# Modulated token mixing with pooling, followed by a top-4 mixture of experts

A Trainium2 kernel in raw Bass, and a series of changes to it. Each change is traced through the code, then its result is given.

The kernel runs phases that compute modulation vectors, mix tiles of up to 128 tokens and route each token to 4 of 32 experts, run the experts, and combine their outputs. In `experts`, each engine walks the same list of up to 65 items, all but SP with `per_class`, which calls `body(i, False)` for 128 rows or `body(i, True)` for 128 rows and a tail of 32. Pool gathers rows and scatters results, the PE transposes and multiplies into PSUM, ScalarE and VectorE split operands into high and low parts and apply the activation, and SP reloads weights. There the order between engines comes from explicit semaphores, and the counts awaited are functions of the item index, so an engine that skips tail work in an item adds the missing increments itself.

## The inputs

The reference program's inputs, by name, type and shape:

~~~text
x_prompt: float32 [1, 1024, 1024]
x_sample: float32 [8, 4, 1024]
state_hgrn: float32 [1, 8, 4, 128, 128]
state_pool: float32 [1, 8, 15, 512]
c_prompt: float32 [1, 1024]
c_sample: float32 [8, 1024]
w_ada: float32 [1, 1024, 6144]
b_ada: float32 [1, 6144]
norm1: float32 [1, 1024]
norm2: float32 [1, 1024]
w_in: float32 [1, 1024, 2560]
lower_bounds: float32 [2, 512]
hgrn_norm: float32 [1, 4, 128]
w_pool: float32 [1, 4, 128, 128]
pool_scale: float32 [1, 512]
w_out: float32 [1, 1024, 1024]
w_router: float32 [1, 1024, 32]
b_router: float32 [1, 32]
w_gu: float32 [1, 32, 1024, 2048]
b_gu: float32 [1, 32, 2048]
w_down: float32 [1, 32, 1024, 1024]
b_down: float32 [1, 32, 1024]
final_norm: float32 [1024]
~~~

## The kernel

This version passes the check below. Parts that the changes do not touch are left out, as marked.

~~~python
from contextlib import ExitStack
import concourse.bass as bass
from concourse import mybir
F32 = mybir.dt.float32
F32R = mybir.dt.float32r
I32 = mybir.dt.int32
U32 = mybir.dt.uint32
ALU = mybir.AluOpType
ACT = mybir.ActivationFunctionType
AX = mybir.AxisListType.X
P = 128
D = 1024
KT = D // P
H = 4
HW = H * P
D_IN = 4 * HW + HW
WINDOWS = (2, 4, 8, 16)
HIST = max(WINDOWS) - 1
NTOK = 1024
NB, TS = 8, 4
NS = NB * TS
TILES = NTOK // P
NT = NTOK + NS
NC = 1 + NB
MODS = 6
SH1, SC1, G1, SH2, SC2, G2 = range(MODS)
E = 32
TOPK = 4
FF = 1024
FT = FF // P
LIMIT = 7.0
ALPHA = 1.702
EPS = 1e-6
ITEM = P
TAIL = 32
REGION = -(-NT // ITEM) * ITEM
SLOTS = E * REGION
ITEMS = E + NT * TOPK // ITEM
IDLE = 2
BLOCKS = (1, 2, 4, 8, 16, 32, 64)
BLOCKS_S = (1, 2)
class Signals(dict):
    def __init__(self, nc, phase):
        super().__init__()
        self.nc, self.phase = nc, phase
    def __missing__(self, name):
        self[name] = self.nc.alloc_semaphore(f"{self.phase}_{name}")
        return self[name]
    def clear(self):
        self.nc.clear_and_free_semaphores(list(self.values()))
        self.nc.all_engine_barrier()
def first_tile(t):
    return isinstance(t, int) and t == 0
def modulation(nc, a, scratch):
    NP = MODS * D // 512
    BUF = 3
    s = Signals(nc, "ada")
    with ExitStack() as ctx:
        def sb(name, shape, dt=F32):
            return ctx.enter_context(nc.sbuf_tensor(name, shape, dt))
# ... lines 61 to 68 left out
        pt = ctx.enter_context(nc.psum_tensor("pt", [P, 512], F32))
        pm = [ctx.enter_context(nc.psum_tensor(f"pm{j}", [P, 512], F32)) for j in range(BUF)]
# ... lines 71 to 73 left out
        def _(sp):
            sp.dma_start(c9[0:1, :], a["c_prompt"]).then_inc(s["c_in"], 16)
            sp.dma_start(c9[1:NC, :], a["c_sample"]).then_inc(s["c_in"], 16)
            with sp.Fori(0, NP // BUF) as i:
                for j in range(BUF):
                    sp.wait_ge(s[f"w_free{j}"], i + 1)
                    sp.wait_ge(s[f"mod_free{j}"], i + 1)
                    cols = bass.ds((i * BUF + j) * 512, 512)
                    sp.dma_start(wada[j][:, :, :], w_view[:, :, cols]).then_inc(s[f"w_in{j}"], 16)
                    sp.dma_start(bada[j][:, :], a["b_ada"][0:1, cols].broadcast_to([NC, 512])).then_inc(s[f"b_in{j}"], 16)
        @block.gpsimd
        def _(pool):
            pool.memset(ident[:, :], 0.0).then_inc(s["ident0"], 1)
            pool.wait_ge(s["ident0"], 1)
            pool.affine_select(out=ident[:, :], in_=ident[:, :], compare_op=ALU.not_equal, fill=1.0,
                               base=0, pattern=[[-1, P]], channel_multiplier=1).then_inc(s["ident"], 1)
            pool.memset(blank[:, :, 0], 0)
            pool.iota(blank[:, :, 1], [[1, SLOTS // P]], base=NT * TOPK, channel_multiplier=SLOTS // P).then_inc(s["blank"], 1)
            pool.wait_ge(s["blank"], 1)
            pool.dma_start(scratch["slots"].rearrange("(p n) c -> p n c", p=P), blank[:, :, :]).then_inc(s["list_out"], 16)
            pool.wait_ge(s["list_out"], 16)
# ... lines 95 to 113 left out
        def _(act):
            act.wait_ge(s["c_in"], 32)
            act.activation(sig[:, :], c9[:, :], ACT.Sigmoid).then_inc(s["c_sig"], 1)
            with act.Fori(0, NP // BUF) as i:
                for j in range(BUF):
                    act.wait_ge(s[f"mod{j}"], i + 1)
                    act.dma_start(scratch["mod"][:, bass.ds((i * BUF + j) * 512, 512)], modt[j][:, :]).then_inc(s[f"mod_out{j}"], 16)
            for j in range(BUF):
                act.wait_ge(s[f"mod_out{j}"], 16 * (NP // BUF) + 16)
# ... lines 123 to 139 left out
def mixing(nc, a, scratch, out, keep):
    s = Signals(nc, "mix")
    with ExitStack() as ctx:
        def sb(name, shape, dt=F32):
            return ctx.enter_context(nc.sbuf_tensor(name, shape, dt))
# ... lines 145 to 177 left out
        A = sb("A", [P, HW])
        S = sb("S", [P, HW])
# ... lines 180 to 208 left out
        pA, pB, pQ, pF, pV, pI, pG, pW = (ctx.enter_context(nc.psum_tensor(n, [P, 512], F32))
                                          for n in ("pA", "pB", "pQ", "pF", "pV", "pI", "pG", "pW"))
        flat_in = w_in[:, :, :].rearrange("p k n -> p (k n)")
        NBH = NB * H
# ... lines 213 to 243 left out
            def store(t):
                sp.wait_ge(s["x1"], t + 1)
                sp.dma_start(scratch["x1"][bass.ds(t * P, P), :], x[:, :]).then_inc(s["x1_out"], 16)
                sp.wait_ge(s["h2"], 2 * t + 2)
                sp.dma_start(scratch["h2"][bass.ds(t * P, P), :], h[:, :]).then_inc(s["h2_out"], 16)
                sp.wait_ge(s["x1_out"], t * 16 + 16)
                sp.sem_inc(s["met"], 1)
# ... lines 251 to 281 left out
        def pe_route(pe, t, T):
            done = t + 1
            pe.wait_ge(s["chosen"], done)
            pe.matmul(pB[0:T, 0:E], tri[0:T, 0:T], chosen[0:T, :], start=True, stop=True)
            pe.matmul(pB[:, E:2 * E], ones[0:T, :], chosen[0:T, :], start=True, stop=True).then_inc(s["rank_mm"], 1)
        def pe_tile(pe, t, T, G, blocks, sample):
            done = t + 1
            def pooling():
                pe.wait_ge(s["w_pool"], 16)
                pe.wait_ge(s["pool_d"], done)
                for m in range(H):
                    last = pe.matmul(pV[:, m * T:(m + 1) * T], w_pool[:, m, :], pw1[:, m * T:(m + 1) * T], start=True, stop=True)
                last.then_inc(s["pool_mm"], 1)
# ... lines 295 to 413 left out
        LV = len(BLOCKS) + 1
# ... lines 415 to 430 left out
        def act_norm(act, src, T, col, done, tag):
            act.activation(junk[0:T, :], src, ACT.Square,
                           accum_out=ss[0:T, col:col + 1]).then_inc(s["ss" + tag], 1)
            act.wait_ge(s["ss" + tag], done)
            act.activation(rs[0:T, col:col + 1], ss[0:T, col:col + 1], ACT.Sqrt, scale=1.0 / D, bias=eps[0:T, :]).then_inc(s["root" + tag], 1)
        def act_route(act, t, T):
            done = t + 1
            act.wait_ge(s["nmax"], done)
            act.activation(sm[0:T, 1:5], top[0:T, 0:TOPK], ACT.Exp, bias=sm[0:T, 0:1], accum_out=sm[0:T, 5:6]).then_inc(s["etop"], 1)
        def act_tile(act, t, T, G, blocks, sample):
            done = t + 1
            n = H * T
            def decays():
                act.wait_ge(s["f"], done)
                act.activation(lf[:, 0:n], f[:, 0:n], ACT.Ln).then_inc(s["lf"], 1)
                act.wait_ge(s["b"], done)
                act.activation(eb[:, 0:n], b[:, 0:n], ACT.Exp).then_inc(s["eb"], 1)
                act.wait_ge(s["dk"], done)
                act.activation(dk[:, 0:n], dk[:, 0:n], ACT.Exp).then_inc(s["ek"], 1)
            def gates():
                act.wait_ge(s["g_mm"], done)
                act.activation(gs[0:T, :], pG[0:T, :], ACT.Sigmoid).then_inc(s["sgg"], 1)
            act.wait_ge(s["x_in"], 16 * done if isinstance(t, int) else t * 16 + 16)
            act_norm(act, x[0:T, :], T, 0, done, "1")
            act.wait_ge(s["hT_ps"], 2 * t + 1)
# ... lines 456 to 461 left out
            act.activation(sgq[:, 0:n], pQ[:, 0:n], ACT.Sigmoid).then_inc(s["sgq"], 1)
            if not sample:
                decays()
            act.wait_ge(s["v_mm"], done)
            if not sample:
                act.wait_ge(s["carried"], done)
                act.activation(vx[:, :, HIST:HIST + T], pV[:, 0:n].rearrange("p (h t) -> p h t", h=H), ACT.Copy).then_inc(s["vx"], 1)
# ... lines 469 to 489 left out
            act.activation(kT[0:T, :], pW[0:T, :], ACT.Copy).then_inc(s["kT"], 1)
            if not sample:
                gates()
            act.wait_ge(s["o_mm"], done)
# ... lines 494 to 520 left out
        def halves(ap, B):
            w = ap.rearrange("p (j two c) -> p j two c", two=2, c=B)
            return w[:, :, 0, :], w[:, :, 1, :], w[:, :, 0, B - 1:B]
        def dve_norm(dve, T, c, n, tag, done):
            dve.wait_ge(s["root" + tag], done)
            dve.reciprocal(rs[0:T, c:c + n], rs[0:T, c:c + n]).then_inc(s["r" + tag], 1)
        def dve_route(dve, t, T):
# ... lines 528 to 530 left out
            dve.wait_ge(s["lg"], done)
            dve.sem_inc(s["met"], 1)
            dve.max(top[0:T, :], lg[0:T, :]).then_inc(s["top"], 1)
            dve.wait_ge(s["top"], done)
# ... lines 535 to 540 left out
            dve.wait_ge(s["rsum"], done)
            pr = probs[0:T, bass.ds(t, 1), :] if not isinstance(t, int) else probs[0:T, t:t + 1, :]
            dve.tensor_scalar(sm[0:T, 8:12], sm[0:T, 1:5], sm[0:T, 6:7], None, ALU.mult).then_inc(s["prob"], 1)
            dve.wait_ge(s["topf"], done)
# ... lines 545 to 551 left out
            dve.tensor_reduce(chosen[0:T, :], hot[0:T, :].rearrange("p (c e) -> p e c", c=TOPK), AX, ALU.add).then_inc(s["chosen"], 1)
            pd = pdense[0:T, bass.ds(t, 1), :] if not isinstance(t, int) else pdense[0:T, t:t + 1, :]
            dve.tensor_reduce(pos[0:T, :], hotp[0:T, :].rearrange("p (c e) -> p e c", c=TOPK), AX, ALU.add).then_inc(s["pd"], 1)
            dve.wait_ge(s["pd"], done)
# ... lines 556 to 566 left out
            dve.wait_ge(s["slotc_free"], done)
            en = entries[:, bass.ds(t, 1)] if not isinstance(t, int) else entries[:, t:t + 1]
            dve.tensor_copy(entry[:, :, :].rearrange("p c w -> p (c w)"), en.rearrange("p o c w -> p (o c w)"))
            dve.tensor_copy(slotc[0:T, :], slotf[0:T, :]).then_inc(s["slotc"], 1)
        def dve_tile(dve, t, T, G, blocks, sample):
            done = t + 1
            n = H * T
            def gates():
                dve.wait_ge(s["sgg"], done)
                dve.tensor_tensor(gs[0:T, :], gs[0:T, :], pG[0:T, :], ALU.mult).then_inc(s["gs"], 1)
            dve_norm(dve, T, 0, 1, "1", done)
            dve.wait_ge(s["r1"], done)
            if not sample:
                dve.wait_ge(s["h2_out"], t * 16 + 16)
            for half in range(2):
# ... lines 582 to 586 left out
            dve.tensor_copy(hT[:, 4 * T:8 * T], pB[:, 0:4 * T]).then_inc(s["hT_hi"], 1)
            if not first_tile(t):
                dve_route(dve, t - 1, P)
            dve.wait_ge(s["sgf"], done)
# ... lines 591 to 595 left out
            dve.wait_ge(s["lf"], done)
            rmask = reset_s if sample else reset
            dve.tensor_tensor_scan(b[:, 0:n], rmask[:, 0:n], lf[:, 0:n], 0.0, ALU.mult, ALU.add).then_inc(s["b"], 1)
            dve.wait_ge(s["b"], done)
# ... lines 600 to 604 left out
            def take(i):
                dve.wait_ge(s["lvl_mm"], base + i + 1)
                if i:
                    dve.wait_ge(s["lvl"], base + i)
                dve.sem_inc(s["met"], 1)
                mask = ident if i == 0 else masks[i - 1]
                dve.copy_predicated(A[0:T, 0:n].rearrange("p (h t) -> p h t", h=H),
                                    mask[0:T, 0:T].bitcast(I32).unsqueeze(1).broadcast_to([T, H, T]),
                                    (pQ if i == 0 else lvl_ps[i % 2])[0:T, 0:n].rearrange("p (h t) -> p h t", h=H)).then_inc(s["lvl"], 1)
            for i, B in enumerate(blocks):
                if i >= 2:
# ... lines 616 to 625 left out
            take(len(blocks))
            if not sample:
                gates()
                dve.wait_ge(s["S_mm"], done)
# ... lines 630 to 669 left out
        def _(dve):
            dve.sem_inc(s["h2_out"], 16)
            dve.sem_inc(s["slotc_free"], 1)
            dve.wait_ge(s["cnt"], 1)
            dve.reciprocal(icnt[:, :, :], icnt[:, :, :]).then_inc(s["icnt_r"], 1)
# ... lines 675 to 698 left out
            M = ITEMS + 1
# ... lines 700 to 743 left out
        def pool_route(pool, t, T):
            done = t + 1
            pool.wait_ge(s["slotc"], done)
            pool.sem_inc(s["met"], 1)
            for c in range(TOPK):
                pool.indirect_dma_start(scratch["slots"][:, :], bass.IndirectOffsetOnAxis(ap=slotc[0:T, c:c + 1], axis=0),
                                        entry[0:T, c, :], None).then_inc(s["listed"], 16)
        def pool_listed(pool, t):
            pool.wait_ge(s["listed"], 64 * t + 64)
            pool.sem_inc(s["slotc_free"], 1)
        def pool_tile(pool, t, T, G, blocks, sample):
            done = t + 1
            n = H * T
            if not first_tile(t):
                pool_route(pool, t - 1, P)
            pool.wait_ge(s["f"], done)
            pool.sem_inc(s["met"], 1)
            pool.tensor_scalar(k[:, 0:n], f[:, 0:n], -1.0, 1.0, ALU.mult, ALU.add).then_inc(s["k"], 1)
            pool.wait_ge(s["q"], done)
# ... lines 763 to 775 left out
            pool.wait_ge(s["vx"], done)
            nb, tt = (NB, TS) if sample else (1, P)
            src = vxs if sample else vx[:, :, :].unsqueeze(2)
            bufs = (pw1, pw2)
            groups = []
            width = HIST + tt
            cur = src
            for g, w in enumerate(WINDOWS):
                sh = w // 2
                nw = width - sh
                dst = bufs[g % 2][:, 0:(H - g) * nb * nw].rearrange("p (h b t) -> p h b t", b=nb, t=nw)
                c = cur if g == 0 else cur[:, 1:]
                if g:
                    pool.wait_ge(s["win"], 4 * t + g)
# ... lines 790 to 796 left out
            pool.tensor_tensor(pw1[:, 0:n].rearrange("p (h b t) -> p h b t", h=H, b=nb), wd[:, 0:n].rearrange("p (h b t) -> p h b t", h=H, b=nb),
                               src[:, :, :, HIST:HIST + tt], ALU.subtract).then_inc(s["pool_d"], 1)
            if not sample:
                pool.wait_ge(s["pool_d"], done)
                pool.sem_inc(s["met"], 1)
                for g, w in enumerate(WINDOWS):
                    last = pool.memset(icnt[:, g, :], 1.0 / w)
# ... lines 804 to 807 left out
            if sample:
# ... lines 809 to 819 left out
                last.then_inc(s["Vz"], 1)
            if not first_tile(t):
                pool_listed(pool, t - 1)
        @block.gpsimd
        def _(pool):
# ... lines 825 to 875 left out
            pool.engine_nop().then_inc(s["consts"], 1)
            pool.sem_inc(s["carried"], 1)
            def prompt_tile(t):
                pool_tile(pool, t, P, P, BLOCKS, False)
                pool.tensor_copy(vx[:, :, 0:HIST], vx[:, :, P:P + HIST]).then_inc(s["carried"], 1)
# ... lines 881 to 887 left out
def experts(nc, a, scratch):
    s = Signals(nc, "moe")
    GRAINS, RING = 2 * KT, 8
    ORDER = [(kt, b) for kt in range(4) for b in range(2)] + [(kt, b) for b in range(2) for kt in range(4, KT)]
    FREED = [2 * kt + 3 if kt < 4 else ORDER.index((kt, 1)) + 1 for kt in range(KT)]
    TAILED = {2: (0,), 4: (1,), 6: (2,), 8: (3, 4), 9: (5,), 10: (6,), 11: (7,)}
    W = FF // 4
    DN = KT // 2
    with ExitStack() as ctx:
        def sb(name, shape, dt=F32):
            return ctx.enter_context(nc.sbuf_tensor(name, shape, dt))
        def ps(name):
            return ctx.enter_context(nc.psum_tensor(name, [P, 512], F32))
# ... lines 901 to 914 left out
        act_t = sb("act_t", [P, W])
        aT_t = xs_t[:, :, :].rearrange("p (c k) t -> p c (k t)", c=2)
        xg = sb("xg", [P, D])
        xs = sb("xs", [P, KT, 2, P], F32R)
# ... lines 919 to 928 left out
        def field(eng, i, c, top):
            return eng.value_load(table[0:1, bass.ds(i * 3 + c, 1)], min_val=0, max_val=top)
        def each_item(eng, body):
            with eng.Fori(0, ITEMS) as i:
                cls = field(eng, i, 0, IDLE)
                with eng.If(cls < IDLE):
                    body(i)
        def per_class(eng, body):
            with eng.Fori(0, ITEMS) as i:
                cls = field(eng, i, 0, IDLE)
                with eng.If(cls < IDLE):
                    with eng.If(cls < 1):
                        body(i, False)
                    with eng.Else():
                        body(i, True)
        def grain(q):
            kt, b = ORDER[q % GRAINS]
            return raw[kt][:, :, b * 512:(b + 1) * 512]
        @block.sync
        def _(sp):
# ... lines 949 to 952 left out
            def load(e, c):
                if c < KT:
                    dst, src = raw[c][:, :, :].rearrange("p u n -> p (u n)"), gu_view[bass.ds(e, 1), c].rearrange("o p n -> (o p) n")
                else:
                    dst, src = raw[c][:, :, :], dn_view[bass.ds(e, 1), :, 2 * (c - KT):2 * (c - KT) + 2, :].rearrange("o p k n -> (o p) k n")
                sp.dma_start(dst, src).then_inc(s[f"raw{c}"], 16)
# ... lines 959 to 963 left out
            def reload(i, e_next, c):
                if c < KT:
                    sp.wait_ge(s["gu_done"], i * GRAINS + FREED[c])
                elif c < KT + DN - 1:
                    sp.wait_ge(s["dn_done"], i * (DN - 1) + c - KT + 1)
                else:
                    sp.wait_ge(s["y_mm1"], i + 1)
                load(e_next, c)
            def item(i):
                e_next = field(sp, i + 1, 1, E - 1)
                for c in range(RING // 2):
                    reload(i, e_next, c)
                with sp.If(field(sp, i + 1, 0, IDLE) < IDLE):
                    for c in range(RING // 2, KT + DN):
                        reload(i, e_next, c)
            each_item(sp, item)
        @block.gpsimd
        def _(pool):
# ... lines 982 to 986 left out
            def load_slots(item):
                first = field(pool, item, 2, SLOTS - ITEM - TAIL)
                pool.dma_start(idx[:, :], scratch["slots"][bass.ds(first, P), :]).then_inc(s["idx"], 16)
                pool.dma_start(idx_t[:, :], scratch["slots"][bass.ds(first + P, TAIL), :]).then_inc(s["idx"], 16)
            def gather(item):
                pool.wait_ge(s["idx"], item * 32 + 32)
                pool.sem_inc(s["met"], 1)
                pool.indirect_dma_start(xg[:, :], None, scratch["h2"][:, :],
                                        bass.IndirectOffsetOnAxis(ap=idx[:, 0:1], axis=0)).then_inc(s["xg"], 16)
                pool.indirect_dma_start(xg_t[:, :], None, scratch["h2"][:, :],
                                        bass.IndirectOffsetOnAxis(ap=idx_t[:, 0:1], axis=0)).then_inc(s["xg_t"], 16)
            load_slots(0)
            gather(0)
            pool.dma_start(dest[:, :], scratch["slots"][0:P, :]).then_inc(s["y_out"], 32)
            def item(i, tail):
                pool.wait_ge(s["y_out"], i * 32 + 32)
                pool.wait_ge(s["xg"], i * 16 + 16)
                pool.wait_ge(s["xg_t"], i * 16 + 16)
                pool.sem_inc(s["met"], 1)
                pool.tensor_copy(dest[:, :], idx[:, :])
                pool.tensor_copy(dest_t[:, :], idx_t[:, :]).then_inc(s["dest"], 1)
                pool.wait_ge(s["dest"], i + 1)
                load_slots(i + 1)
                pool.wait_ge(s["x_ps"], i * 2 + 2)
                pool.wait_ge(s["xt_ps"], i + 1)
                gather(i + 1)
                if tail:
                    pool.wait_ge(s["y_t"], i + 2)
                    pool.sem_inc(s["met"], 1)
                    pool.indirect_dma_start(scratch["y"][:, :], bass.IndirectOffsetOnAxis(ap=dest_t[:, 1:2], axis=0),
                                            act1[0:TAIL, :], None, bounds_check=NT * TOPK - 1, oob_is_err=False).then_inc(s["y_out"], 16)
                pool.wait_ge(s["y0"], i + 2)
                pool.wait_ge(s["y1"], i + 2)
                pool.sem_inc(s["met"], 1)
                pool.indirect_dma_start(scratch["y"][:, :], bass.IndirectOffsetOnAxis(ap=dest[:, 1:2], axis=0),
                                        y[:, :], None, bounds_check=NT * TOPK - 1, oob_is_err=False).then_inc(s["y_out"], 16 if tail else 32)
                with pool.If(field(pool, i + 1, 0, IDLE) == IDLE):
                    pool.wait_ge(s["y_out"], i * 32 + 64)
                    pool.wait_ge(s["xg"], i * 16 + 32)
                    pool.wait_ge(s["xg_t"], i * 16 + 32)
                    pool.sem_inc(s["met"], 1)
            per_class(pool, item)
        @block.tensor
        def _(pe):
            def transpose_rows(item, half):
                if half == 0:
                    pe.wait_ge(s["xg"], item * 16 + 16)
                else:
                    pe.wait_ge(s["xlo"], item * 2 + 1)
                for c in range(4):
                    last = pe.transpose(pt[1][:, c * P:(c + 1) * P], xg[:, (half * 4 + c) * P:(half * 4 + c + 1) * P], identm[:, :])
                last.then_inc(s["x_ps"], 1)
            def transpose_act(i, b):
                pe.wait_ge(s["act"], i * 2 + b + 1)
                for c in range(4):
                    last = pe.transpose(pt[0][:, c * P:(c + 1) * P], act1[:, (b * 4 + c) * P:(b * 4 + c + 1) * P], identm[:, :])
                last.then_inc(s["aT_ps"], 1)
            def down(i, kt, n):
                return pe.matmul(py[n][:, :], aT[:, kt, :], raw[KT + kt // 2][:, kt % 2, n * 512:(n + 1) * 512],
                                 start=(kt == 0), stop=(kt == KT - 1))
            def tail_rows(i):
                pe.wait_ge(s["xg_t"], i * 16 + 16)
                pe.sem_inc(s["met"], 1)
                for kt in range(KT):
                    last = pe.transpose(py[1][:, kt * TAIL:(kt + 1) * TAIL], xg_t[:, kt * P:(kt + 1) * P], identm[0:TAIL, 0:TAIL])
                last.then_inc(s["xt_ps"], 1)
            def tail_bias():
                for g in range(4):
                    pe.matmul(py[0][g * TAIL:(g + 1) * TAIL, :], sel[:, 0:TAIL].bitcast(F32),
                              bgu[:, :].rearrange("e (u n) -> e u n", u=2)[:, :, g * W:(g + 1) * W].bitcast(F32), start=True, stop=False)
            def tail_up(kt):
                for g in range(4):
                    last = pe.matmul(py[0][g * TAIL:(g + 1) * TAIL, :], xs_t[:, kt, :], raw[kt][:, :, g * W:(g + 1) * W],
                                     start=False, stop=(kt == KT - 1))
                return last
            def tail_act(i):
                pe.wait_ge(s["act_t"], i + 1)
                for c in range(2):
                    last = pe.transpose(pg[0][0][:, c * P:(c + 1) * P], act_t[:, c * P:(c + 1) * P], identm[:, :])
                last.then_inc(s["aTt_ps"], 1)
            def tail_down(kt):
                g, c = kt // 2, kt % 2
                for n in range(4):
                    last = pe.matmul(pg[1][0][n * TAIL:(n + 1) * TAIL, 0:W], aT_t[:, c, g * TAIL:(g + 1) * TAIL],
                                     raw[KT + g][:, c, n * W:(n + 1) * W], start=(kt == 0), stop=(kt == KT - 1))
                return last
            def item(i, tail):
                if tail:
                    pe.wait_ge(s["y1"], i + 1)
                    tail_rows(i)
                for q, (kt, b) in enumerate(ORDER):
                    if kt == 0:
                        if b == 0:
                            pe.wait_ge(s["sel"], i + 1)
                            pe.wait_ge(s["xlo"], i * 2 + 2)
                        pe.wait_ge(s["up"], i * 2 + 1 + b)
                        if b == 0:
                            pe.wait_ge(s["y_t"], i + 1)
                            if not tail:
                                for name in ("xt_ps", "gt_mm", "aTt_ps", "yt_mm"):
                                    pe.sem_inc(s[name], 1)
                        for u in range(2):
                            pe.matmul(pg[u][b][:, :], sel[:, :], bgu[:, u * FF + b * 512:u * FF + (b + 1) * 512], start=True, stop=False)
                    pe.wait_ge(s["lo"], i * GRAINS + q + 1)
                    wh, wl = hi[q % RING], lo[q % RING]
                    if tail and q == 2:
                        pe.wait_ge(s["xt"], i + 1)
                        pe.wait_ge(s["y0"], i + 1)
                        pe.sem_inc(s["met"], 1)
                        tail_bias()
                    if tail:
                        for k in TAILED.get(q, ()):
                            last = tail_up(k)
                        if q == GRAINS - 5:
                            last.then_inc(s["gt_mm"], 1)
                    for u in range(2):
                        pe.matmul(pg[u][b][:, :], xs[:, kt, 0, :], wh[:, u, :], start=False, stop=False)
                        pe.matmul(pg[u][b][:, :], xs[:, kt, 0, :], wl[:, u, :], start=False, stop=False)
                    for u in range(2):
                        last = pe.matmul(pg[u][b][:, :], xs[:, kt, 1, :], wh[:, u, :], start=False, stop=(kt == KT - 1))
                    last.then_inc(s["gu_done"], 1)
                transpose_act(i, 0)
                if tail:
                    tail_act(i)
                transpose_rows(i + 1, 0)
                pe.wait_ge(s["aT"], i * 2 + 1)
                pe.wait_ge(s["y0"], i + 1)
                pe.wait_ge(s["y1"], i + 1)
                for kt in range(KT - 2):
                    if kt % 2 == 0:
                        pe.wait_ge(s[f"raw{KT + kt // 2}"], i * 16 + 16)
                    if kt == 2:
                        transpose_act(i, 1)
                    if kt == 3:
                        transpose_rows(i + 1, 1)
                    if kt == 4:
                        pe.wait_ge(s["aT"], i * 2 + 2)
                    if tail:
                        if kt == 0:
                            pe.wait_ge(s["aT_t"], i + 1)
                        tail_down(kt)
                    for n in range(2):
                        last = down(i, kt, n)
                    if kt % 2:
                        last.then_inc(s["dn_done"], 1)
                pe.wait_ge(s[f"raw{KT + DN - 1}"], i * 16 + 16)
                if tail:
                    tail_down(KT - 2)
                    tail_down(KT - 1).then_inc(s["yt_mm"], 1)
                for n in range(2):
                    for kt in (KT - 2, KT - 1):
                        last = down(i, kt, n)
                    last.then_inc(s[f"y_mm{n}"], 1)
            pe.wait_ge(s["ident"], 1)
            pe.wait_ge(s["table"], 16)
            for half in range(2):
                transpose_rows(0, half)
            pe.wait_ge(s["bgu"], 1)
            per_class(pe, item)
        @block.scalar
        def _(act):
            def split_hi(i, q):
                kt, b = ORDER[q % GRAINS]
                act.wait_ge(s[f"raw{kt}"], (i + q // GRAINS) * 16 + 16)
                if q >= RING:
                    act.wait_ge(s["gu_done"], i * GRAINS + q - RING + 1)
                act.activation(hi[q % RING][:, :, :], grain(q), ACT.Copy).then_inc(s["hi"], 1)
            def rows_hi(item, half):
                act.wait_ge(s["x_ps"], item * 2 + half + 1)
                act.activation(xs[:, half * 4:half * 4 + 4, 0, :], pt[1][:, :].rearrange("p (k t) -> p k t", k=4), ACT.Copy).then_inc(s["xhi"], 1)
            def squash(i, b):
                act.wait_ge(s["gate"], i * 2 + b + 1)
                act.activation(sig[:, :], gate[:, :], ACT.Sigmoid, scale=ALPHA).then_inc(s["sig"], 1)
            def act_cols(i, b):
                act.wait_ge(s["aT_ps"], i * 2 + b + 1)
                act.activation(aT[:, b * 4:b * 4 + 4, :], pt[0][:, :].rearrange("p (k t) -> p k t", k=4), ACT.Copy).then_inc(s["aT"], 1)
            def item(i, tail):
                if tail:
                    act.wait_ge(s["xt_ps"], i + 1)
                    act.activation(xs_t[:, :, :], py[1][:, 0:KT * TAIL].rearrange("p (k t) -> p k t", k=KT), ACT.Copy).then_inc(s["xt"], 1)
                for q in range(RING, GRAINS):
                    split_hi(i, q)
                if not tail:
                    for name in ("xt", "sig_t", "aT_t", "y_t"):
                        act.sem_inc(s[name], 1)
                if tail:
                    act.wait_ge(s["gate_t"], i + 1)
                    act.activation(sig[:, 0:W], gate[:, 0:W], ACT.Sigmoid, scale=ALPHA).then_inc(s["sig_t"], 1)
                squash(i, 0)
                for q in range(3):
                    split_hi(i, GRAINS + q)
                act_cols(i, 0)
                if tail:
                    act.wait_ge(s["aTt_ps"], i + 1)
                    act.activation(aT_t, pg[0][0][:, 0:2 * P].rearrange("p (c t) -> p c t", c=2), ACT.Copy).then_inc(s["aT_t"], 1)
                squash(i, 1)
                rows_hi(i + 1, 0)
                split_hi(i, GRAINS + 3)
                act_cols(i, 1)
                rows_hi(i + 1, 1)
                for q in range(4, RING):
                    split_hi(i, GRAINS + q)
                if tail:
                    act.wait_ge(s["yt_mm"], i + 1)
                    for n in range(4):
                        last = act.activation(act1[0:TAIL, n * W:(n + 1) * W], pg[1][0][n * TAIL:(n + 1) * TAIL, 0:W], ACT.Copy)
                    last.then_inc(s["y_t"], 1)
                act.wait_ge(s["y_mm0"], i + 1)
                act.wait_ge(s["y_out"], i * 32 + 32)
                act.activation(y[:, 0:512], py[0][:, :], ACT.Copy).then_inc(s["y0"], 1)
            act.sem_inc(s["y0"], 1)
            act.sem_inc(s["y_t"], 1)
            act.wait_ge(s["b_in"], 32)
            act.activation(bgu[:, :], raw[KT + DN - 1][0:2 * E, :, :].rearrange("e u n -> e (u n)"), ACT.Copy).then_inc(s["bgu_hi"], 1)
            act.wait_ge(s["table"], 16)
            for half in range(2):
                rows_hi(0, half)
            for q in range(RING):
                split_hi(0, q)
            per_class(act, item)
        @block.vector
        def _(dve):
            def split_lo(i, q):
                dve.wait_ge(s["hi"], i * GRAINS + q + 1)
                dve.tensor_tensor(lo[q % RING][:, :, :], grain(q), hi[q % RING][:, :, :].bitcast(F32), ALU.subtract).then_inc(s["lo"], 1)
            def rows_lo(item, half):
                dve.wait_ge(s["xhi"], item * 2 + half + 1)
                dve.tensor_tensor(xs[:, half * 4:half * 4 + 4, 1, :], pt[1][:, :].rearrange("p (k t) -> p k t", k=4),
                                  xs[:, half * 4:half * 4 + 4, 0, :].bitcast(F32), ALU.subtract).then_inc(s["xlo"], 1)
            def swiglu(i, b):
                dve.wait_ge(s["gu_done"], i * GRAINS + (GRAINS - 4 if b == 0 else GRAINS))
                if b:
                    dve.wait_ge(s["act"], i * 2 + 1)
                else:
                    dve.wait_ge(s["act_t"], i + 1)
                    dve.wait_ge(s["y_out"], i * 32 + 32)
# ... lines 1223 to 1230 left out
            def swiglu_tail(i):
                dve.wait_ge(s["gt_mm"], i + 1)
                dve.tensor_scalar(gate[:, 0:W], py[0][:, 0:W], LIMIT, None, ALU.min).then_inc(s["gate_t"], 1)
                dve.tensor_scalar(up[:, 0:W], py[0][:, W:2 * W], -LIMIT, LIMIT, ALU.max, ALU.min).then_inc(s["up_t"], 1)
                dve.wait_ge(s["sig_t"], i + 1)
                dve.tensor_tensor(gate[:, 0:W], gate[:, 0:W], sig[:, 0:W], ALU.mult).then_inc(s["glu_t"], 1)
                dve.wait_ge(s["glu_t"], i + 1)
# ... lines 1238 to 1240 left out
            def select(item):
                e = field(dve, item, 1, E - 1)
                dve.tensor_copy(sel[:, :].unsqueeze(1), eye[:, bass.ds(e, 1)].unsqueeze(2).broadcast_to([2 * E, 1, P])).then_inc(s["sel"], 1)
            def item(i, tail):
                for q in range(RING, GRAINS):
                    split_lo(i, q)
                if tail:
                    swiglu_tail(i)
                else:
                    for name in ("gate_t", "up_t", "glu_t", "act_t"):
                        dve.sem_inc(s[name], 1)
                swiglu(i, 0)
                for q in range(2):
                    split_lo(i, GRAINS + q)
                swiglu(i, 1)
                rows_lo(i + 1, 0)
                split_lo(i, GRAINS + 2)
                split_lo(i, GRAINS + 3)
                rows_lo(i + 1, 1)
                for q in range(4, RING):
                    split_lo(i, GRAINS + q)
                select(i + 1)
                dve.wait_ge(s["y_mm1"], i + 1)
                dve.wait_ge(s["y_out"], i * 32 + 32)
                dve.tensor_copy(y[:, 512:1024], py[1][:, :]).then_inc(s["y1"], 1)
            dve.sem_inc(s["y1"], 1)
            dve.sem_inc(s["up"], 2)
            dve.wait_ge(s["ident"], 1)
            for half in range(2):
# ... lines 1270 to 1282 left out
def combination(nc, a, scratch, out, keep):
    with ExitStack() as ctx:
        def sb(name, shape, dt=F32):
            return ctx.enter_context(nc.sbuf_tensor(name, shape, dt))
        def two(name, shape, dt=F32):
            return [sb(f"{name}{j}", shape, dt) for j in range(2)]
# ... lines 1289 to 1297 left out
        ppT = [ctx.enter_context(nc.psum_tensor(f"ppT{j}", [P, 512], F32)) for j in range(2)]
        pb = [[ctx.enter_context(nc.psum_tensor(f"pb{j}{c}", [P, 512], F32)) for c in range(2)] for j in range(2)]
        block = ctx.enter_context(nc.Block())
        PAIRS = TILES // 2
        def all_tiles(eng, body, T_last=NS):
            with eng.Fori(0, PAIRS) as i:
                for u in range(2):
                    body(i, u, P, i * 2 + u, False)
            body(PAIRS, 0, T_last, TILES, True)
        def all_tiles_lagged(eng, first, second):
            def each(part, i, u, sample=False):
                part(i, u, NS if sample else P, TILES if sample else i * 2 + u, sample)
            each(first, 0, 0)
            with eng.Fori(0, PAIRS - 1) as i:
# ... lines 1312 to 1320 left out
        def pick(ap, t, T):
            return ap[0:T, t:t + 1, :] if isinstance(t, int) else ap[0:T, bass.ds(t, 1), :]
        @block.sync
        def _(sp):
# ... lines 1325 to 1329 left out
            def tile(i, u, T, t, sample):
                sp.wait_ge(s[f"sum{u}"], i + 1)
                rows = scratch["y"].rearrange("(t c) d -> t (c d)", c=TOPK)
                sp.dma_start(yk[u][0:T, :, :].rearrange("p c d -> p (c d)"), rows[NTOK:NT, :] if sample else rows[bass.ds(t * P, P), :]).then_inc(s[f"yk{u}"], 16)
                src = scratch["x1"][NTOK:NT, :] if sample else scratch["x1"][bass.ds(t * P, P), :]
                sp.dma_start(x1[u][0:T, :], src).then_inc(s[f"x1{u}"], 16)
            all_tiles(sp, tile)
        @block.gpsimd
        def _(pool):
            for u in range(2):
                pool.sem_inc(s[f"sum{u}"], 1)
            def tile(i, u, T, t, sample):
                g = gate2_s if sample else gate2
                pool.wait_ge(s["rows"], 16 * (NB + 3))
                pool.wait_ge(s[f"weighed{u}"], i + 1)
                pool.tensor_tensor(acc[u][0:T, :], acc[u][0:T, :], g[0:T, :], ALU.mult).then_inc(s[f"gated{u}"], 1)
                pool.wait_ge(s[f"gated{u}"], i + 1)
                pool.wait_ge(s[f"x1{u}"], i * 16 + 16)
                pool.tensor_tensor(acc[u][0:T, :], acc[u][0:T, :], x1[u][0:T, :], ALU.add).then_inc(s[f"sum{u}"], 1)
            all_tiles(pool, tile)
        @block.tensor
        def _(pe):
            pe.wait_ge(s["rows"], 16 * (NB + 3))
            def tile(i, u, T, t, sample):
                pe.wait_ge(s[f"picked{u}"], i + 1)
                pe.transpose(ppT[u][0:E, 0:T], pd[u][0:T, :], ident[0:T, 0:T]).then_inc(s[f"pT_ps{u}"], 1)
                pe.wait_ge(s[f"pT{u}"], i + 1)
                for c in range(2):
                    last = pe.matmul(pb[u][c][0:T, :], pT[u][:, 0:T], bdown[:, c * 512:(c + 1) * 512], start=True, stop=True)
                last.then_inc(s[f"bias{u}"], 1)
            all_tiles(pe, tile)
        @block.scalar
        def _(act):
            for u in range(2):
                act.sem_inc(s[f"out{u}"], 16)
            def tile(i, u, T, t, sample):
                act.wait_ge(s[f"pT_ps{u}"], i + 1)
                act.activation(pT[u][:, 0:T], ppT[u][0:E, 0:T], ACT.Copy).then_inc(s[f"pT{u}"], 1)
            def norm(i, u, T, t, sample):
                act.wait_ge(s["epsc"], 1)
                act.wait_ge(s[f"sum{u}"], i + 2)
                act.activation(sq[0:T, :], acc[u][0:T, :], ACT.Square, accum_out=ss[u][0:T, :]).then_inc(s[f"ss{u}"], 1)
                act.wait_ge(s[f"ss{u}"], i + 1)
                act.activation(r[u][0:T, :], ss[u][0:T, :], ACT.Sqrt, scale=1.0 / D, bias=eps[0:T, :]).then_inc(s[f"root{u}"], 1)
                act.wait_ge(s[f"res{u}"], i + 1)
                dst = out["y_s"].rearrange("b t d -> (b t) d") if sample else out["y_p"][0, bass.ds(t * P, P), :]
                act.dma_start(dst, res[u][0:T, :]).then_inc(s[f"out{u}"], 16)
            all_tiles_lagged(act, tile, norm)
# ... lines 1378 to 1380 left out
        def _(dve):
            dve.memset(eps[:, :], EPS).then_inc(s["epsc"], 1)
            dve.wait_ge(s["rows"], 16 * (NB + 3))
            def tile(i, u, T, t, sample):
# ... lines 1385 to 1393 left out
                for c in range(1, TOPK):
                    dve.wait_ge(s[f"part{u}"], i * (TOPK - 1) + c)
                    last = dve.scalar_tensor_tensor(out=acc[u][0:T, :], in0=yk[u][0:T, c, :], scalar=pr[u][0:T, c:c + 1],
                                                    in1=acc[u][0:T, :], op0=ALU.mult, op1=ALU.add)
                    last.then_inc(s[f"part{u}" if c < TOPK - 1 else f"weighed{u}"], 1)
            def norm(i, u, T, t, sample):
                dve.wait_ge(s[f"root{u}"], i + 1)
                dve.reciprocal(r[u][0:T, :], r[u][0:T, :]).then_inc(s[f"r{u}"], 1)
                dve.wait_ge(s[f"r{u}"], i + 1)
                dve.wait_ge(s[f"out{u}"], i * 16 + 16)
                dve.scalar_tensor_tensor(out=res[u][0:T, :], in0=acc[u][0:T, :], scalar=r[u][0:T, 0:1], in1=fnorm[0:T, :],
                                         op0=ALU.mult, op1=ALU.mult).then_inc(s[f"res{u}"], 1)
            all_tiles_lagged(dve, tile, norm)
def build(nc, a, out):
    def dram(name, shape, dt=F32):
        return nc.dram_tensor(name, shape, dt, kind="Internal").ap()
# ... lines 1410 to 1417 left out
    with ExitStack() as ctx:
        keep = {
            "probs": ctx.enter_context(nc.sbuf_tensor("probs", [P, TILES + 1, TOPK], F32)),
            "pdense": ctx.enter_context(nc.sbuf_tensor("pdense", [P, TILES + 1, E], F32)),
            "ident": ctx.enter_context(nc.sbuf_tensor("ident", [P, P], F32)),
# ... lines 1423 to 1427 left out
OUTPUTS = {
# ... lines 1429 to 1431 left out
def kernel(**inputs):
# ... lines 1433 to 1437 left out
    for name, value in inputs.items():
        arrays["in_" + name] = np.ascontiguousarray(value)
        a[name] = nc.dram_tensor("in_" + name, arrays["in_" + name].shape, F32, kind="ExternalInput").ap()
    out = {name: nc.dram_tensor("out_" + name, shape, F32, kind="ExternalOutput").ap() for name, shape in OUTPUTS.items()}
# ... lines 1442 to 1445 left out
~~~

## The check

Each version is built for the chip and then run in the instruction-level simulator with its race detector on. The run must end, and the outputs must be finite and agree with the reference within bounds. A version can fail by a data race (a PSUM bank conflict among them), a semaphore race, a deadlock, NaN or inf, wrong values, a read of memory that it has not written, or a refusal by the build. The simulator fills memory that was never written with NaN and refuses most reads of bytes that still belong to an earlier tile.

## Change 1, to the kernel above

~~~diff
--- before.py
+++ after.py
@@ -1074,6 +1074,9 @@
                 if tail:
                     pe.wait_ge(s["y1"], i + 1)
                     tail_rows(i)
+                else:
+                    for name in ("xt_ps", "gt_mm", "aTt_ps", "yt_mm"):
+                        pe.sem_inc(s[name], 1)
                 for q, (kt, b) in enumerate(ORDER):
                     if kt == 0:
                         if b == 0:
@@ -1082,9 +1085,6 @@
                         pe.wait_ge(s["up"], i * 2 + 1 + b)
                         if b == 0:
                             pe.wait_ge(s["y_t"], i + 1)
-                            if not tail:
-                                for name in ("xt_ps", "gt_mm", "aTt_ps", "yt_mm"):
-                                    pe.sem_inc(s[name], 1)
                         for u in range(2):
                             pe.matmul(pg[u][b][:, :], sel[:, :], bgu[:, u * FF + b * 512:u * FF + (b + 1) * 512], start=True, stop=False)
                     pe.wait_ge(s["lo"], i * GRAINS + q + 1)
@@ -1164,11 +1164,11 @@
                 if tail:
                     act.wait_ge(s["xt_ps"], i + 1)
                     act.activation(xs_t[:, :, :], py[1][:, 0:KT * TAIL].rearrange("p (k t) -> p k t", k=KT), ACT.Copy).then_inc(s["xt"], 1)
+                else:
+                    for name in ("xt", "sig_t", "aT_t", "y_t"):
+                        act.sem_inc(s[name], 1)
                 for q in range(RING, GRAINS):
                     split_hi(i, q)
-                if not tail:
-                    for name in ("xt", "sig_t", "aT_t", "y_t"):
-                        act.sem_inc(s[name], 1)
                 if tail:
                     act.wait_ge(s["gate_t"], i + 1)
                     act.activation(sig[:, 0:W], gate[:, 0:W], ACT.Sigmoid, scale=ALPHA).then_inc(s["sig_t"], 1)
~~~

For items without a tail, the change moves the PE's increments of `xt_ps`, `gt_mm`, `aTt_ps` and `yt_mm`, and ScalarE's of `xt`, `sig_t`, `aT_t` and `y_t`, to the start of the item. Two things are to be checked: whether `yt_mm` reaches a tail item's count only after its last `tail_down` matmul completes, and whether `y_t` reaches its count only after the copies into `act1` complete.

In tail item `i`, `tail_down(KT - 1).then_inc(s["yt_mm"], 1)` takes `yt_mm` from `i` to `i + 1`. ScalarE's `act.wait_ge(s["yt_mm"], i + 1)` guards four copies from `pg[1][0]`. The PE then issues four `down` matmuls and enters item `i + 1`. Without a tail, that item now opens with `pe.sem_inc(s[name], 1)`, and no wait lies between.

The Trainium skill's page "PSUM — Partial Sum Buffer" says a semaphore op runs on the sequencer once earlier instructions are dispatched, complete or not. The bare increment can therefore bring `yt_mm` to `i + 1` while the matmul is in flight. Two unordered updates can each meet ScalarE's wait: a semaphore race, with copies of unfinished sums.

The copies raise `y_t` to `i + 2`. ScalarE's increment for item `i + 1` no longer follows `split_hi`, whose `gu_done` wait needed the PE past `y_t >= i + 2`. It too can supply `i + 2` before `act1` is complete. That second fault comes later, because ScalarE must first pass its `yt_mm` wait, which the PE's increment does not need.

Verdict: it fails with a semaphore race.

Result: the version failed with a semaphore race.

~~~text
SemaphoreRace: PE (I-2993) increments semaphore 134:moe_yt_mm from 2 to 3 and is not ordered after Activation (I-3810)'s wait for it >= 2, which can be met by PE (I-3506) (incremented it to 2) and also by this update: on hardware the wait may pass after either.
~~~

## Change 2, to the kernel above

~~~diff
--- before.py
+++ after.py
@@ -1164,11 +1164,11 @@
                 if tail:
                     act.wait_ge(s["xt_ps"], i + 1)
                     act.activation(xs_t[:, :, :], py[1][:, 0:KT * TAIL].rearrange("p (k t) -> p k t", k=KT), ACT.Copy).then_inc(s["xt"], 1)
+                else:
+                    for name in ("xt", "sig_t", "aT_t", "y_t"):
+                        act.sem_inc(s[name], 1)
                 for q in range(RING, GRAINS):
                     split_hi(i, q)
-                if not tail:
-                    for name in ("xt", "sig_t", "aT_t", "y_t"):
-                        act.sem_inc(s[name], 1)
                 if tail:
                     act.wait_ge(s["gate_t"], i + 1)
                     act.activation(sig[:, 0:W], gate[:, 0:W], ACT.Sigmoid, scale=ALPHA).then_inc(s["sig_t"], 1)
~~~

For items without a tail, the change moves ScalarE's increments of `xt`, `sig_t`, `aT_t` and `y_t` from after the `split_hi` loop to before it. Two things are to be checked: whether the PE's wait on `y_t` still implies that the preceding tail item's reads of `pg[1][0]` have finished, and whether Pool's wait on `y_t` still implies that `act1` is fully written before its scatter.

`y_t` is 1 before the items, so tail item `i` raises it to `i + 2` with `last.then_inc(s["y_t"], 1)`. In item `i + 1` the PE asks for that `i + 2` before its bias matmuls write `pg[1][0]`. If this item has no tail, ScalarE's bare increment of `y_t` now opens it. By the Trainium skill's page "PSUM — Partial Sum Buffer" a semaphore op awaits only dispatch of earlier instructions, so it can supply `i + 2` while the copies still read `pg[1][0]`.

Pool's `pool.wait_ge(s["y_t"], i + 2)` precedes the scatter of `act1[0:TAIL, :]`. The increment used to follow `split_hi(i + 1, 8)`, whose wait `gu_done >= (i + 1) * 16 + 1` needs a matmul issued after the PE saw `i + 2`. Now only the waits on `y_mm0` and `y_out` intervene, and neither follows the copies.

Two unordered updates can meet Pool's wait: a semaphore race, with unfinished rows scattered. Pool's wait is met before the PE's: Pool parks there after issuing `gather(i + 1)`, whose `xg` the PE needs to leave item `i`.

Verdict: it fails with a semaphore race.

Result: the version failed with a semaphore race.

~~~text
SemaphoreRace: Activation (I-3570) increments semaphore 130:moe_y_t from 3 to 4 and is not ordered after Pool (I-2911)'s wait for it >= 3, which can be met by Activation (I-3813) (incremented it to 3) and also by this update: on hardware the wait may pass after either.
~~~

## Change 3, to the kernel above

~~~diff
--- before.py
+++ after.py
@@ -1046,7 +1046,6 @@
                                  start=(kt == 0), stop=(kt == KT - 1))
             def tail_rows(i):
                 pe.wait_ge(s["xg_t"], i * 16 + 16)
-                pe.sem_inc(s["met"], 1)
                 for kt in range(KT):
                     last = pe.transpose(py[1][:, kt * TAIL:(kt + 1) * TAIL], xg_t[:, kt * P:(kt + 1) * P], identm[0:TAIL, 0:TAIL])
                 last.then_inc(s["xt_ps"], 1)
@@ -1074,6 +1073,9 @@
                 if tail:
                     pe.wait_ge(s["y1"], i + 1)
                     tail_rows(i)
+                else:
+                    for name in ("xt_ps", "gt_mm", "aTt_ps", "yt_mm"):
+                        pe.sem_inc(s[name], 1)
                 for q, (kt, b) in enumerate(ORDER):
                     if kt == 0:
                         if b == 0:
@@ -1082,9 +1084,6 @@
                         pe.wait_ge(s["up"], i * 2 + 1 + b)
                         if b == 0:
                             pe.wait_ge(s["y_t"], i + 1)
-                            if not tail:
-                                for name in ("xt_ps", "gt_mm", "aTt_ps", "yt_mm"):
-                                    pe.sem_inc(s[name], 1)
                         for u in range(2):
                             pe.matmul(pg[u][b][:, :], sel[:, :], bgu[:, u * FF + b * 512:u * FF + (b + 1) * 512], start=True, stop=False)
                     pe.wait_ge(s["lo"], i * GRAINS + q + 1)
@@ -1092,7 +1091,6 @@
                     if tail and q == 2:
                         pe.wait_ge(s["xt"], i + 1)
                         pe.wait_ge(s["y0"], i + 1)
-                        pe.sem_inc(s["met"], 1)
                         tail_bias()
                     if tail:
                         for k in TAILED.get(q, ()):
@@ -1164,11 +1162,11 @@
                 if tail:
                     act.wait_ge(s["xt_ps"], i + 1)
                     act.activation(xs_t[:, :, :], py[1][:, 0:KT * TAIL].rearrange("p (k t) -> p k t", k=KT), ACT.Copy).then_inc(s["xt"], 1)
+                else:
+                    for name in ("xt", "sig_t", "aT_t", "y_t"):
+                        act.sem_inc(s[name], 1)
                 for q in range(RING, GRAINS):
                     split_hi(i, q)
-                if not tail:
-                    for name in ("xt", "sig_t", "aT_t", "y_t"):
-                        act.sem_inc(s[name], 1)
                 if tail:
                     act.wait_ge(s["gate_t"], i + 1)
                     act.activation(sig[:, 0:W], gate[:, 0:W], ACT.Sigmoid, scale=ALPHA).then_inc(s["sig_t"], 1)
~~~

The change moves the PE's and ScalarE's increments for items without a tail to the item's start, and drops two of the PE's `met` increments. Two things are to be checked: whether `y_t` counts a tail item only once its copies from `pg[1][0]` into `act1` are complete, and whether `yt_mm` counts a tail item only once its last `tail_down` matmul is complete.

The four copies into `act1` end with `last.then_inc(s["y_t"], 1)`, which makes `y_t` equal `i + 2` in tail item `i`. ScalarE's increment for a following item without a tail used to stand behind `split_hi`, whose `gu_done` wait needs PE grains issued after `y_t >= i + 2`. It now opens the item, ordered after no copy's completion, so `i + 2` can appear early.

The items before tail item `i` leave `yt_mm` at `i`, and `tail_down(KT - 1).then_inc(s["yt_mm"], 1)` adds one when it completes. Behind that matmul the PE issues four `down` matmuls, then `pe.sem_inc(s[name], 1)` of item `i + 1`, with no wait between. The Trainium skill's page "PSUM — Partial Sum Buffer" lets a semaphore op fire while matmuls are in flight. `act.wait_ge(s["yt_mm"], i + 1)` can thus be met by either update: a semaphore race over `pg[1][0]`.

This race is met before the one on `y_t`, since ScalarE reaches its bare increment only after its own `yt_mm` wait. The dropped `met` increments leave the waits on `xg_t`, `xt` and `y0` in place.

Verdict: it fails with a semaphore race.

Result: the version failed with a semaphore race.

~~~text
SemaphoreRace: PE (I-2993) increments semaphore 134:moe_yt_mm from 2 to 3 and is not ordered after Activation (I-3808)'s wait for it >= 2, which can be met by PE (I-3504) (incremented it to 2) and also by this update: on hardware the wait may pass after either.
~~~

## Change 4, to the kernel above

~~~diff
--- before.py
+++ after.py
@@ -1092,7 +1092,6 @@
                     if tail and q == 2:
                         pe.wait_ge(s["xt"], i + 1)
                         pe.wait_ge(s["y0"], i + 1)
-                        pe.sem_inc(s["met"], 1)
                         tail_bias()
                     if tail:
                         for k in TAILED.get(q, ()):
~~~

The change removes the PE's increment of `met` between the waits on `xt` and `y0` and the call of `tail_bias`. Two things are to be checked: whether the matmuls into `py[0]` stay ordered after the copy from `py[0]` to `y` and the write of `xs_t`, and whether no wait in `experts` depends on the count that `met` reaches.

`y0` is 1 before the items, and every `act.activation(y[:, 0:512], py[0][:, :], ACT.Copy).then_inc(s["y0"], 1)` adds one, so `y0 >= i + 1` means that the copy of item `i - 1` is complete. `xt` gains one per item; in tail item `i` the activation that writes `xs_t` brings it to `i + 1`. A following item's bare increment of `xt` stands behind `split_hi`, which awaits that item's `gu_done`. Both waits still precede `tail_bias()` on the PE, whose four matmuls write 32 partitions of `py[0]` each. `tail_up(0)`, the first reader of `xs_t`, comes after them. The removed line wrote no buffer, so this order holds.

`met` is raised on the PE only in tail items, with no matching increment in items without a tail, and Pool adds to it at its own pace. Its total is therefore no function of `i`. The printed waits in `experts` ask for counts such as `i + 1` or `i * 32 + 32` of other semaphores. One increment fewer per tail item withholds nothing from them.

Verdict: it passes the check.

Result: the version passed the check.

## Change 5, to the kernel above

~~~diff
--- before.py
+++ after.py
@@ -1082,9 +1082,6 @@
                         pe.wait_ge(s["up"], i * 2 + 1 + b)
                         if b == 0:
                             pe.wait_ge(s["y_t"], i + 1)
-                            if not tail:
-                                for name in ("xt_ps", "gt_mm", "aTt_ps", "yt_mm"):
-                                    pe.sem_inc(s[name], 1)
                         for u in range(2):
                             pe.matmul(pg[u][b][:, :], sel[:, :], bgu[:, u * FF + b * 512:u * FF + (b + 1) * 512], start=True, stop=False)
                     pe.wait_ge(s["lo"], i * GRAINS + q + 1)
~~~

The change removes the PE's increments of `xt_ps`, `gt_mm`, `aTt_ps` and `yt_mm` for items without a tail. Two things are to be checked: whether `xt_ps` reaches `i + 1` in every item for Pool's wait before `gather(i + 1)`, and whether `gt_mm`, `aTt_ps` and `yt_mm` reach `i + 1` in a tail item that follows items without a tail.

`pool.wait_ge(s["xt_ps"], i + 1)` stands in Pool's `item` for both classes, ahead of `gather(i + 1)`. The PE raised `xt_ps` in two places: `tail_rows`, called only under `if tail:`, and the removed loop. Take the first item `i` without a tail. The `i` items before it added one each, so `xt_ps` is `i`, and item `i` adds nothing.

Pool parks at `i + 1` and does not issue `gather(i + 1)`. Gathers 0 to `i` have brought `xg` to `16 * (i + 1)`. The PE, after its 16 grains and `transpose_act(i, 0)`, enters `transpose_rows(i + 1, 0)` and awaits `xg` at `(i + 1) * 16 + 16`, which only `gather(i + 1)` supplies. Any further increment of `xt_ps` is in a later tail item, behind this wait on the PE. Pool waits for the PE and the PE for Pool.

`gt_mm`, `aTt_ps` and `yt_mm` would also fall short, reaching `j + 1 - m` in a tail item `j` after `m` items without one. The PE never leaves item `i`, so those waits come too late to matter: a deadlock on `xt_ps`.

Verdict: it deadlocks.

Result: the version deadlocked.

~~~text
DeadlockException: Deadlock detected!
simulate(): machine quiescent with 15 timeline(s) still parked — deadlock:
  Core 0: PL waits for PE, PE waits for PL.
  The program has branches, so an instruction said to be still to come may never run.
  Core 0: PL is stuck at I-4658 (FusedRegOps, just before kernel.py:994): moe_xt_ps (Sem127) is 0 and must be >= 1. PE I-3222 (Matmult, kernel.py:1051) would add 1, but comes 44 instructions after I-3163, where PE is stuck.
  Core 0: PE is stuck at I-3163 (Matmult, kernel.py:1037): moe_xg (Sem122) is 16 and must be >= 32. PL I-2806 (DMACopy, kernel.py:994) would add 16, but comes 3 instructions after I-4658, where PL is stuck; 1 more instruction would add to it.
  Core 0: SP is stuck at I-4642 (FusedRegOps, just before kernel.py:958): moe_dn_done (Sem116) is 0 and must be >= 1
~~~
